# A change to a kernel

A Trainium2 kernel in raw Bass. Each change is traced through the code before it is run; then its result is given, and at the end why.

## The inputs

From the reference program:

~~~python
D_MODEL = 1024
BATCH = 1
SEQ = 2048
DEPTH = 2
DEC_BATCH = 1
DEC_SEQ = 512
PAST_LEN = 128
N_MIXERS = 2
EPS = 1e-6
N_MEM = 256
MEM_HEADS = 4
MEM_HDIM = 64
MEM_WIDTH = MEM_HEADS * MEM_HDIM
MLA_HEADS = 12
QK_NOPE = 64
QK_ROPE = 32
QK_HEAD = QK_NOPE + QK_ROPE
V_HEAD = 64
Q_LORA = 384
KV_LORA = 256
MLA_WIDTH = MLA_HEADS * V_HEAD
ROPE_BASE = 10000.0
Q_BLOCK = 128
CHUNK = 128
SG_GROUPS = 8
SG_WIDTH = 768
SG_GDIM = SG_WIDTH // SG_GROUPS
BRANCH = MLA_WIDTH + MEM_WIDTH
IN_A = Q_LORA + KV_LORA + QK_ROPE + MEM_WIDTH + BRANCH
IN_B = 2 * SG_WIDTH + MEM_WIDTH + BRANCH
N_A = (DEPTH + 1) // 2
N_B = DEPTH // 2
kernel_name = 'hybrid_mla_sgu_memory_encoder'
_drawn_inputs = setup_inputs
def setup_inputs(seed: int = 0) -> dict:
    key = jax.random.key(seed)
    ks = jax.random.split(key, 22)
    f = jnp.float32
    def nrm(k, shape, scale):
        return jax.random.normal(k, shape, f) * scale
    def gain(k, shape):
        return 1.0 + 0.02 * jax.random.normal(k, shape, f)
    return {
        'x_prompt': nrm(ks[0], (BATCH, SEQ, D_MODEL), 1.0),
        'x_sample': nrm(ks[1], (DEC_BATCH, DEC_SEQ, D_MODEL), 1.0),
        'mem_prompt': nrm(ks[2], (BATCH, N_MEM, D_MODEL), 1.0),
        'mem_sample': nrm(ks[3], (DEC_BATCH, N_MEM, D_MODEL), 1.0),
        'ln_g': gain(ks[4], (DEPTH, D_MODEL)),
        'w_in_a': nrm(ks[5], (N_A, D_MODEL, IN_A), D_MODEL ** -0.5),
        'a_qlat_g': gain(ks[6], (N_A, Q_LORA)),
        'a_kvlat_g': gain(ks[7], (N_A, KV_LORA)),
        'a_w_uq': nrm(ks[8], (N_A, Q_LORA, MLA_HEADS * QK_HEAD), Q_LORA ** -0.5),
        'a_w_ukv': nrm(ks[9], (N_A, KV_LORA, MLA_HEADS * (QK_NOPE + V_HEAD)), KV_LORA ** -0.5),
        'a_q_norm_g': gain(ks[10], (N_A, QK_HEAD)),
        'a_k_norm_g': gain(ks[11], (N_A, QK_HEAD)),
        'w_in_b': nrm(ks[12], (N_B, D_MODEL, IN_B), D_MODEL ** -0.5),
        'b_v_norm_g': gain(ks[13], (N_B, SG_WIDTH)),
        'b_w_s': nrm(ks[14], (N_B, SG_GROUPS, CHUNK, CHUNK), CHUNK ** -0.5),
        'b_bias': 1.0 + 0.1 * jax.random.normal(ks[15], (N_B, SG_GROUPS, CHUNK), f),
        'mem_norm_g': gain(ks[16], (DEPTH, D_MODEL)),
        'w_mem_kv': nrm(ks[17], (DEPTH, D_MODEL, 2 * MEM_WIDTH), D_MODEL ** -0.5),
        'mem_q_norm_g': gain(ks[18], (DEPTH, MEM_HDIM)),
        'mem_k_norm_g': gain(ks[19], (DEPTH, MEM_HDIM)),
        'w_out': nrm(ks[20], (DEPTH, BRANCH, D_MODEL), BRANCH ** -0.5),
    }
def setup_inputs(seed=0):
    import zlib
    import numpy as np
    out = dict(_drawn_inputs(seed))
    spreads = {}
    factors = {'ln_g': 4.082,
     'a_qlat_g': 8.0,
     'a_kvlat_g': 8.0,
     'a_q_norm_g': 8.0,
     'a_k_norm_g': 8.0,
     'b_v_norm_g': 8.0,
     'mem_norm_g': 8.0,
     'mem_q_norm_g': 8.0,
     'mem_k_norm_g': 8.0}
    for name, (base, spread) in spreads.items():
        noise = np.random.default_rng([zlib.crc32(name.encode()), seed]).standard_normal(out[name].shape)
        drawn = base * np.exp(spread * noise) if base else spread * noise
        out[name] = __import__('jax').numpy.asarray(drawn.astype(out[name].dtype))
    for name, factor in factors.items():
        out[name] = (out[name] * factor).astype(out[name].dtype)
    return out
~~~

## The kernel

This version passes the check below. Parts that the changes do not touch are left out, as marked.

~~~python
from contextlib import ExitStack
import numpy as np
import concourse.bass as bass
from concourse import mybir
ALU = mybir.AluOpType
ACT = mybir.ActivationFunctionType
AX = mybir.AxisListType
F32 = mybir.dt.float32
F32R = mybir.dt.float32r
P = 128
D = 1024
KD = D // P
PROMPT, SAMPLE, MEM = 2048, 512, 256
TOK = PROMPT + SAMPLE
TILES = TOK // P
PT_TILES = PROMPT // P
MEM_TILES = 2 * MEM // P
EPS = 1e-6
QL, KVL, RP, NOPE, VH, NH = 384, 256, 32, 64, 64, 12
QK = NOPE + RP
# ... lines 21 to 23 left out
MIX = 768
SGG, SGD = 8, 96
BLK = 512
def f32(ap):
    return ap.bitcast(F32)
# ... lines 29 to 36 left out
class Space:
# ... lines 38 to 46 left out
    def sb(self, name, shape, dt=F32):
        return self.ctx.enter_context(self.nc.sbuf_tensor(f"{self.name}_{name}", shape, dt, side=self.side))
    def ps(self, name, shape):
        return self.ctx.enter_context(self.nc.psum_tensor(f"{self.name}_{name}", shape, F32))
    def sem(self, name):
        self.sems.append(self.nc.alloc_semaphore(f"{self.name}_{name}"))
        return self.sems[-1]
def after(eng, sem, value):
    if not isinstance(value, int) or value > 0:
        eng.wait_ge(sem, value)
# ... lines 57 to 62 left out
class Plan:
# ... lines 64 to 73 left out
    def slot(self, n):
        at = n % self.slots * self.width
# ... lines 76 to 121 left out
class Tile:
    def __init__(self, j, u, by=0):
        a = u + by
        self.n, self.slot, self.half, self.known = j * 2 + a, a % 2, j + a // 2, isinstance(j, int)
    def within(self, tiles):
        return not self.known or 0 <= self.n < tiles
# ... lines 128 to 130 left out
class NormTranspose:
    SLOTS = 3
    def __init__(self, s, K, order, gains, hT, banks, used, lean=False, h=None, stored=None):
        self.K, self.order, self.gains, self.hT = K, order, gains, hT
        self.N = len(order)
        self.banks, self.used, self.lean = banks, used, lean
        self.at = {i: n for n, (i, _, _) in enumerate(order)}
# ... lines 138 to 140 left out
        self.junk = None if lean else s.sb("n_junk", [P, D])
# ... lines 142 to 154 left out
        return sum(1 for i, _, _ in self.order[:max(n, 0)] if i < TILES)
# ... lines 156 to 168 left out
    def square(self, act, n):
# ... lines 170 to 174 left out
        act.activation(out, self.x[:, n % 2, :], ACT.Square, scale=float(D) ** -0.5,
                       accum_out=self.ms[:, n % 2:n % 2 + 1]).then_inc(self.sq, 1)
# ... lines 177 to 185 left out
    def scale(self, dve, n):
# ... lines 187 to 214 left out
    def ready(self, pe, i):
        pe.wait_ge(self.lo_in, self.at[i] * 2 + 2)
    def part(self, i, a, k):
        return self.h[:, self.at[i] % self.slots, a, k * P:(k + 1) * P]
class HeadsAhead:
    STEPS = 5
# ... lines 221 to 226 stand in the diff
class KeysAhead:
    def __init__(self, s):
        self.k0 = s.sb("k0", [QK + 1, 2, TOK], F32R)
        self.q = s.sb("q", [QK + 1, 4, 2, BLK], F32R)
# ... lines 231 to 236 stand in the diff
                         qT[part * 4:(part + 1) * 4, head // 4, :, head % 4, a].rearrange("t d n -> d t n")
                         ).then_inc(self.q_load[quad], 16)
    def load_first(self, sp, kT, a, b):
        for n, sem in ((0, self.kh_load[0]), (1, self.kl_load[0])):
            sp.dma_start(f32(self.k0[0:QK, n, a * P:b * P]).rearrange("d (t n) -> d t n", n=P),
                         kT[a:b, 0, 0:QK, n, 0].rearrange("t p n -> p t n")).then_inc(sem, 16)
def latents(nc, K, A, plan, following, order, gains, hT, latT, kpe_all, ahead):
    QW, KW = QL, KVL + RP
    with Space(nc, "lat") as s:
# ... lines 246 to 252 stand in the diff
        st = s.sb("st", [P, 2, 2, QL + KVL], F32R)
        acc = [s.ps(f"acc{u}", [P, 2, BLK]) for u in range(2)]
        pt = s.ps("pt", [P, 2 * BLK])
        g_in, mm, sq, eps_in, rstd_in, normed, turned, hi_in, lo_in, kpe_in = (
            s.sem(n) for n in ("gains", "mm", "sq", "eps", "rstd", "normed", "turned", "hi", "lo", "kpe"))
# ... lines 258 to 265 left out
        with nc.Block() as block:
# ... lines 267 to 338 left out
            def _(act):
# ... lines 340 to 344 left out
                def square(i):
                    a = acc[i % 2]
                    act.wait_ge(mm, i + 1)
# ... lines 348 to 355 stand in the diff
                    after(act, stored[i % 2], (i // 2) * 16)
                    act.copy(st[:, i % 2, 0, :], pt[:, 0:QL + KVL]).then_inc(hi_in, 1)
                def step(i):
                    turned = list(norm.between(i, i + 1))
# ... lines 360 to 392 left out
            def _(dve):
# ... lines 394 to 400 left out
                def scale(i):
# ... lines 402 to 429 left out
def heads(nc, K, A, ahead, keys, latT, kpe_all, qT, kT, vS):
    G, HPG = 3, 4
    H = RP // 2
    QW, NW = NH * QK, NH * NOPE
    KB = QW // P // G
    with Space(nc, "hd") as s:
        w, lat, lat_in = ahead.w, ahead.lat, ahead.lat_in
        cosq = s.sb("cosq", [P, TILES, RP])
        sinq = s.sb("sinq", [P, TILES, RP])
        krope = s.sb("krope", [P, TILES, RP])
        tmpa = s.sb("tmpa", [P, TILES, RP])
        tmpb = s.sb("tmpb", [P, TILES, RP])
# ... lines 442 to 448 stand in the diff
        rstd = s.sb("rstd", [P, 2, NH])
        qn = s.sb("qn", [P, 2, NH, QK])
        kn = s.sb("kn", [P, 2, NH, QK])
        qs = s.sb("qs", [P, NH, QK])
        ks = s.sb("ks", [P, NH, NOPE])
        m1 = s.sb("m1", [P, NH, RP])
        m2 = s.sb("m2", [P, NH, RP])
        vst = s.sb("vst", [P, 2, NH, 2, VH], F32R)
        stq = s.sb("stq", [QK, G, HPG, 2, P], F32R)
        stk = s.sb("stk", [P, G, 2, KB, P], F32R)
# ... lines 459 to 476 stand in the diff
                def load_lat(t):
                    sp.dma_start(f32(lat[:, t.slot]), latT[bass.ds(t.n, 1)].rearrange(
                        "o p a n -> (o p) a n")).then_inc(lat_in[t.slot], 16)
                def store_q(t, c):
                    sp.wait_ge(q_lo, t.n * G + (c + 1))
                    sp.dma_start(qT[bass.ds(t.n, 1), c].rearrange("o d h a t -> (o d) (h a t)"),
                                 f32(stq[:, c]).rearrange("d h a t -> d (h a t)")).then_inc(q_st[c], 16)
# ... lines 484 to 497 left out
                def step(j, u):
                    t, t1, t2 = Tile(j, u), Tile(j, u, -1), Tile(j, u, -2)
# ... lines 500 to 504 left out
                    if Tile(j, u, 2).within(TILES):
                        sp.wait_ge(kv_mm, t.n + 1)
                        load_lat(Tile(j, u, 2))
                    if t1.within(TILES):
                        for c in range(G):
                            store_q(t1, c)
                    if t.n in (6, 10):
# ... lines 512 to 527 stand in the diff
                def turn_k(t, c):
                    if c == 0:
                        pe.wait_ge(k_sc, t.n + 1)
                        pe.wait_ge(k_rope, t.n + 1)
                    if c < 2:
                        pe.wait_ge(q_lo, t.n * G + (c + 2))
# ... lines 534 to 540 left out
                def turn_q(t, c):
                    if c == 0:
                        pe.wait_ge(q_rope, t.n + 1)
                    if c < 2:
                        after(pe, k_lo, t.n * G + (c - 1))
                    else:
                        pe.wait_ge(q_lo, t.n * G + 1)
# ... lines 548 to 553 stand in the diff
                        after(pe, q_out, t.n)
                        after(pe, q_sq, t.n)
                    for c in range(G):
                        if t.within(TILES):
                            for k in range(3):
                                cs = slice(c * HPG * QK, (c + 1) * HPG * QK)
                                m = product(pe, pq[:, c, 0:HPG * QK], lat[:, t.slot, 0, k * P:(k + 1) * P],
                                            lat[:, t.slot, 1, k * P:(k + 1) * P], w.hi["uq"][:, k, cs],
                                            w.lo["uq"][:, k, cs], k == 0, k == 2)
                            if c == G - 1:
# ... lines 564 to 569 stand in the diff
                        after(pe, v_lo, t.n)
                    for c in range(G):
                        if t.within(TILES):
# ... lines 573 to 576 left out
                                            lat[:, t.slot, 1, kk * P:(kk + 1) * P], w.hi["ukv"][:, k, cs],
                                            w.lo["ukv"][:, k, cs], k == 0, k == 1)
                            if c == G - 1:
# ... lines 580 to 585 stand in the diff
                run_tiles(DRAIN, step)
            @block.scalar
            def _(act):
                def copy_q(t, c):
                    act.wait_ge(q_turned, t.n * G + (c + 1))
                    if t.known and t.n == 0:
                        act.wait_ge(gains, 17)
                    after(act, q_st[c], t.n * 16)
                    act.activation(stq[:, c, :, 0], pt[1 - c % 2][0:QK], ACT.Copy,
                                   scale=gcol[:, 0:1]).then_inc(q_hi, 1)
# ... lines 596 to 602 left out
                def key_square(t):
                    act.wait_ge(kv_mm, t.n + 1)
                    after(act, k_red, t.n)
                    act.activation(sqk[:].rearrange("p (h n) -> p h n", h=NH), kv[:, :, 0:NOPE], ACT.Square,
                                   scale=float(QK) ** -0.5).then_inc(k_sq, 1)
# ... lines 608 to 620 left out
                def step(j, u):
                    t, t1, t2 = Tile(j, u), Tile(j, u, -1), Tile(j, u, -2)
# ... lines 623 to 640 left out
            def _(pool):
                gb = lambda n, a, b: graw[:, n:n + 1, a:b].broadcast_to([P, TILES, b - a])
# ... lines 643 to 661 stand in the diff
                                       ALU.pow).then_inc(q_rstd, 1)
                def query_rope(t):
                    pool.wait_ge(q_sc, t.n + 1)
                    if t.n == 0:
                        pool.wait_ge(made, 2)
# ... lines 667 to 672 left out
                    pool.tensor_tensor(m2[:, :, 0:H], x[:, :, H:RP], s0, ALU.mult).then_inc(q_m, 1)
                    pool.tensor_tensor(m2[:, :, H:RP], x[:, :, 0:H], s1, ALU.mult).then_inc(q_m, 1)
                    pool.wait_ge(q_m, t.n * 3 + 3)
                    pool.tensor_tensor(x, m1[:], m2[:], ALU.add).then_inc(q_rope, 1)
                def key_root(t):
                    pool.wait_ge(k_mean, t.n + 1)
                    pool.tensor_tensor(rstd[:, 1, :], mean[:, 1, :], K.mhalf[:, 0:NH],
# ... lines 680 to 685 stand in the diff
                                       krope[:, bass.ds(t.n, 1), :].broadcast_to([P, NH, RP]),
# ... lines 687 to 701 stand in the diff
                    dve.wait_ge(q_hi, t.n * G + (c + 1))
                    dve.scalar_tensor_tensor(stq[:, c, :, 1, :], pt[1 - c % 2][0:QK], gcol[:, 0:1],
                                             f32(stq[:, c, :, 0, :]), ALU.mult, ALU.subtract
                                             ).then_inc(q_lo, 1)
                def low_k(t, c):
# ... lines 707 to 712 stand in the diff
                                      pkv[:].rearrange("p g (h n) -> p (g h) n", h=HPG)[:, :, NOPE:],
                                      f32(vst[:, t.slot, :, 1, :]), ALU.subtract).then_inc(v_lo, 1)
                def key_mean(t):
                    dve.wait_ge(k_sq, t.n + 1)
                    dve.tensor_reduce(mean[:, 1, :], sqk[:].rearrange("p (h n) -> p h n", h=NH), AX.X,
                                      ALU.add).then_inc(k_red, 1)
                    dve.wait_ge(k_red, t.n + 1)
# ... lines 720 to 729 left out
                def query_mean(t):
                    dve.wait_ge(q_sq, t.n + 1)
                    dve.tensor_reduce(mean[:, 0, :], sqq[:].rearrange("p (h n) -> p h n", h=NH), AX.X,
                                      ALU.add).then_inc(q_red, 1)
                    dve.wait_ge(q_red, t.n + 1)
                    dve.tensor_scalar(mean[:, 0, :], mean[:, 0, :], EPS, 1.0, ALU.add,
                                      ALU.mult).then_inc(q_mean, 1)
                def query_scale(t):
                    dve.wait_ge(q_rstd, t.n + 1)
                    after(dve, q_turned, (t.n - 1) * G)
# ... lines 740 to 774 stand in the diff
    UNITS, ADDS, PIECES = 34, 29, 68
    LEAD = 22
    def __init__(self, n):
        self.n, self.head, self.part = n, n // self.PARTS, n % self.PARTS
        self.sample = self.part == self.PARTS - 1
        self.pairs = 2 if self.sample else 8
        self.pieces = 4 if self.sample else 16
        self.slot, self.quad, self.kv = n % 2, n % 4, self.head % 2
        self.half, self.turn = n // 2, n // 4
        self.g0 = self.head * self.UNITS + 8 * self.part
        self.sum0 = self.head * self.ADDS + 7 * self.part
        self.mx0 = self.head * self.PIECES + 16 * self.part
        self.tile0 = PT_TILES if self.sample else 0
        self.after_sample = n > 0 and self.part == 0
    def ahead(self, by):
        return Chunk(self.n + by)
    def exists(self):
        return 0 <= self.n < self.COUNT
def before(c, by):
    return Chunk(c.n - by)
def unit(g):
    head, rest = g // Chunk.UNITS, g % Chunk.UNITS
# ... lines 797 to 801 left out
def max_pieces(c, t):
    at = 2 * (c.g0 + t) + Chunk.LEAD
    head, rest = at // Chunk.PIECES, at % Chunk.PIECES
    ahead = Chunk(head * Chunk.PARTS + min(rest // 16, Chunk.PARTS - 1))
    return ahead, [at - ahead.mx0, at - ahead.mx0 + 1] if ahead.exists() else []
def attention(nc, K, keys, flow, mem_rows, qT, kT, vS, omix, sums_out):
    SCALE = float(QK) ** -0.5
    VL, VR = VH, 2 * VH + 33
    ROW_LO, ROW_HI = VH, 96
    KB = 3
    with Space(nc, "at") as s:
        kt, qt = (keys.k0, s.sb("k1", [QK + 1, 2, TOK], F32R)), keys.q
        v = s.sb("v", [P, 2, TILES, VR + 1], F32R)
        pick = s.sb("pick", [P, 98], F32R)
        ph = s.sb("ph", [P, 4, 2, BLK], F32R)
        pl = s.sb("pl", [P, 4, 2, BLK], F32R)
        acc = s.sb("acc", [P, 2, 2 * BLK])
# ... lines 819 to 826 stand in the diff
        ost = s.sb("ost", [VH, 2, BLK])
        sc = [s.ps(f"sc{u}", [P, 2, BLK]) for u in range(2)]
        o_hi = s.ps("o_hi", [P, BLK])
# ... lines 830 to 842 stand in the diff
        def key_pieces(head):
            first, last = head * QK, (head + 1) * QK
            for block in range(first // P, (last - 1) // P + 1):
# ... lines 846 to 852 stand in the diff
        def has_before(c):
            return c.n > 0
        def total_at(c):
            return 2 if before(c, 1).sample else 1
        def free_of_sum(c, t):
            if c.g0 + t < 4:
                return 0
            u, at = unit(c.g0 + t - 4)
            return u.sum0 + max(at, 1)
        with nc.Block() as block:
            @block.sync
            def _(sp):
                def load_q(c):
                    keys.load_q(sp, qT, c.head, c.part, c.quad)
                def load_k(head):
                    for a, sem in ((0, kh_load), (1, kl_load)):
                        for row0, block, p0, n in key_pieces(head):
                            sp.dma_start(f32(kt[head % 2][row0:row0 + n, a]).rearrange("d (t n) -> d t n", n=P),
                                         kT[:, block // KB, p0:p0 + n, a, block % KB].rearrange("t p n -> p t n")
                                         ).then_inc(sem[head % 2], 16)
                def load_v(head):
                    sp.dma_start(f32(v[:, head % 2, :, 0:2 * VH]),
# ... lines 875 to 885 stand in the diff
                    sp.wait_ge(low_in, c.n + 1)
                    sp.dma_start(sum_rows(c, 1), low[ROW_LO:ROW_LO + 1, c.slot, :]).then_inc(o_out[c.slot], 16)
                    if has_before(c):
                        sp.dma_start(sum_rows(before(c, 1), 0),
                                     low[ROW_HI:ROW_HI + 1, c.slot, :]).then_inc(o_out[c.slot], 16)
                    sp.wait_ge(o_in, c.n + 1)
# ... lines 892 to 900 stand in the diff
                    nxt = c.ahead(1)
                    if c.ahead(3).exists():
# ... lines 903 to 920 left out
                last = Chunk(Chunk.COUNT - 1)
                store(last)
                sp.wait_ge(low_in, last.n + 2)
                sp.dma_start(sum_rows(last, 0), low[ROW_HI:ROW_HI + 1, 1 - last.slot, :]
                             ).then_inc(o_out[1 - last.slot], 16)
            @block.tensor
            def _(pe):
# ... lines 928 to 934 stand in the diff
                    for b in range(2):
                        ks = slice((c.tile0 + 2 * t + b) * P, (c.tile0 + 2 * t + b + 1) * P)
                        pe.matmul(sc[g][:, b, :], kt[c.kv][:, 0, ks], qt[:, c.quad, 0, :], start=True,
                                  stop=False)
                        pe.matmul(sc[g][:, b, :], kt[c.kv][0:QK, 0, ks], qt[0:QK, c.quad, 1, :], start=False,
                                  stop=False)
                        m = pe.matmul(sc[g][:, b, :], kt[c.kv][0:QK, 1, ks], qt[0:QK, c.quad, 0, :],
                                      start=False, stop=True)
                    m.then_inc(scored, 1)
                def maximum(c, pieces):
                    for n in pieces:
                        if n == 0:
                            pe.wait_ge(q_load[c.quad], c.turn * 32 + 32)
                            pe.wait_ge(kh_load[c.kv], keys_loaded(c))
                        after(pe, mx_in, c.mx0 + (n - 1))
                        qn, kb = (n, c.part) if c.sample else (n // 4, n % 4)
                        pe.matmul(mxp[n % 2][:], qt[0:QK, c.quad, 0, qn * P:(qn + 1) * P],
                                  kt[c.kv][0:QK, 0, kb * BLK:(kb + 1) * BLK], start=True,
# ... lines 953 to 958 stand in the diff
                    g = (c.g0 + t) % 4
                    pe.wait_ge(p_lo, c.g0 + (t + 1))
                    first, last = t == 0, t == c.pairs - 1
# ... lines 962 to 967 left out
                    m.then_inc(valued, 1)
                def total(c, alone=False):
                    pe.wait_ge(tot_lo_in, c.n + 1)
                    pe.wait_ge(low_in, c.n + 1)
                    for n, part in enumerate((tot_hi, tot_lo)):
                        m = pe.matmul(o_lo[0:ROW_HI + 1, :], pick[:, 0:ROW_HI + 1], part[:, c.slot, :],
# ... lines 974 to 983 stand in the diff
                def step(c):
                    nxt, prev = c.ahead(1), before(c, 1)
# ... lines 986 to 1000 left out
                last = Chunk(Chunk.COUNT - 1)
# ... lines 1002 to 1004 left out
            def _(act):
# ... lines 1006 to 1035 left out
                last = Chunk(Chunk.COUNT - 1)
# ... lines 1037 to 1044 left out
            def _(pool):
# ... lines 1046 to 1062 left out
                def step(c):
                    prev = before(c, 1)
                    for t in range(c.pairs):
# ... lines 1066 to 1070 left out
                        if t > 0:
# ... lines 1072 to 1077 left out
                            pool.tensor_tensor(acc[:, c.slot, :],
                                               f32(ph[:, (g - 1) % 4]).rearrange("p b n -> p (b n)")
                                               if t == 1 else acc[:, c.slot, :], now,
# ... lines 1081 to 1098 stand in the diff
                total_lo(last)
                join(last)
            @block.vector
            def _(dve):
                def maxima(c, pieces):
                    for n in pieces:
                        dve.wait_ge(mx_mm, c.mx0 + (n + 1))
                        if n == 0:
                            after(dve, neg_in, c.n - 1)
                        dve.tensor_reduce(mx[:, c.slot, n:n + 1], mxp[n % 2][:], AX.X, ALU.max).then_inc(mx_in, 1)
                    if len(pieces) and pieces[-1] == c.pieces - 1:
                        dve.wait_ge(mx_in, c.mx0 + c.pieces)
                        if c.n >= 2:
                            dve.wait_ge(row_in[c.slot], c.half * 64)
                        dve.tensor_reduce(neg[:, c.slot, :], mx[:, c.slot, 0:c.pieces].rearrange("p (q n) -> p q n", q=4),
                                          AX.X, ALU.max, negate=True).then_inc(neg_in, 1)
                def low_of(c, t):
                    g = (c.g0 + t) % 4
                    dve.wait_ge(p_in, c.g0 + (t + 1))
                    after(dve, valued, c.g0 + (t - 3))
                    dve.tensor_tensor(pl[:, g], sc[g % 2][:], f32(ph[:, g]), ALU.subtract).then_inc(p_lo, 1)
                def halves(c):
# ... lines 1121 to 1127 stand in the diff
                        low_of(c, t)
                        if has_before(c) and t == 1:
# ... lines 1130 to 1138 left out
class Flow:
    def __init__(self, s):
        self.first, self.second, self.share = None, None, None
# ... lines 1142 to 1145 left out
        self.o_in = [[s.sem(f"o_in{n}{u}") for u in range(2)] for n in range(2)]
# ... lines 1147 to 1155 left out
    def load_gates(self, sp, layer, i, omix, sgT):
        u, ts, sem = i % 2, slice(i * P, (i + 1) * P), self.o_in[layer][i % 2]
        for view, src in zip(self.gate_views(u), (omix, sgT)):
            sp.dma_start(view, src[:, ts].rearrange("(k p) t -> p k t", p=P)).then_inc(sem, 16)
    def load_share(self, sp, i, inv_s, r):
        ts = slice(i * P, (i + 1) * P)
# ... lines 1162 to 1164 left out
    def wait_mixed(self, sp):
        last = Chunk(Chunk.COUNT - 1)
# ... lines 1167 to 1180 left out
class Spaced:
# ... lines 1182 to 1186 left out
    def of(tiles, k, width):
        per = D // width
        return tiles[:, k // per, (k % per) * width:(k % per + 1) * width]
def gate_memory(nc, K, plan, following, g_k, g_q, hT, flow, layer, mem_rows, omix, sgT, sums=None, inv_s=None):
    SC = float(MHD) ** -0.5
    TB = 2
# ... lines 1193 to 1197 left out
    with Space(nc, name) as s:
# ... lines 1199 to 1234 left out
        kv_mm, k_sq, k_red, k_mean, k_rstd, v_hi, v_lo, k_normed, k_turned, k_hi, k_lo = (
            s.sem(n) for n in ("kv_mm", "k_sq", "k_red", "k_mean", "k_rstd", "v_hi", "v_lo", "k_normed",
                               "k_turned", "k_hi", "k_lo"))
# ... lines 1238 to 1245 left out
        with nc.Block() as block:
# ... lines 1247 to 1305 left out
            def _(pe):
# ... lines 1307 to 1338 left out
                def gates(b, f, ks=range(KD)):
# ... lines 1340 to 1346 left out
                    for k in ks:
# ... lines 1348 to 1350 left out
                        last = product(pe, gate[m % 2][:, f % 2, :], w.hi["g"][:, k, fs], w.lo["g"][:, k, fs],
# ... lines 1352 to 1363 left out
                def scores(i):
                    group = i // PT_TILES
                    pe.wait_ge(ql, 2 * i + 2)
                    after(pe, exps, i * MH)
                    for n in range(MH):
                        pe.matmul(s_ps[:, n, :], q_both[:, n, :], M.k_hi[:, group, n, :], start=True, stop=False)
                        m = pe.matmul(s_ps[:, n, :], q_both[:, n, :], M.k_lo[:, group, n, :], start=False, stop=True)
                    m.then_inc(scored, 1)
# ... lines 1372 to 1378 left out
                def values(b, half):
                    group = TB * b // PT_TILES
                    if half == 0:
                        pe.wait_ge(plo, TB * (b + 1))
                    after(pe, o_in, 2 * b + half)
                    for n in range(2 * half, 2 * half + 2):
                        out = ot[:, (n % 2) * W:(n % 2 + 1) * W]
                        for c in range(2):
                            vt = M.v[:, group, c, n].rearrange("p a d -> p (a d)")
                            pe.matmul(out, vt, p_hi[:, 2 * n + c, :], start=c == 0, stop=False)
                            m = pe.matmul(out, vt, p_lo[:, 2 * n + c, :], start=False, stop=c == 1)
                    m.then_inc(valued, 1)
# ... lines 1391 to 1440 left out
            def _(act):
# ... lines 1442 to 1469 left out
                def q_round(i):
                    act.wait_ge(turned, i + 1)
                    after(act, scored, i)
                    for c in range(2):
                        act.activation(q_both[half_of(c), c::2, :], t_ps[half_of(c), :, :], ACT.Copy,
                                       scale=g[half_of(c), 0:1]).then_inc(qh, 1)
                def exp(i):
# ... lines 1477 to 1479 left out
                    for n in range(MH):
                        act.activation(e[:, i % 2, n, :], s_ps[:, n, :], ACT.Exp, bias=ntop[:, n:n + 1],
                                       scale=SC, accum_out=total[:, n:n + 1]).then_inc(exps, 1)
# ... lines 1483 to 1576 left out
                def maximum(i):
                    dve.wait_ge(scored, i + 1)
                    dve.tensor_reduce(top[:], s_ps[:], AX.X, ALU.max).then_inc(top_in, 1)
                    dve.wait_ge(top_in, i + 1)
                    after(dve, exps, i * MH)
                    dve.tensor_scalar(ntop[:], top[:], -SC, None, ALU.mult).then_inc(ntop_in, 1)
# ... lines 1583 to 1637 left out
        o_in = flow.o_in[layer]
# ... lines 1639 to 1766 left out
        junk = s.sb("junk", [P, MIX])
# ... lines 1768 to 1777 left out
        (g_in, gelu, sq, eps_in, rstd_in, normed, vh, vl, mixed, o_in, turned, copied) = (
            s.sem(n) for n in ("g_in", "gelu", "sq", "eps", "rstd_in", "normed", "vh", "vl", "mixed",
                               "o_in", "turned", "copied"))
# ... lines 1781 to 1975 left out
def build(nc, A):
# ... lines 1977 to 1981 left out
    kT = scratch("kT", [TILES, 3, P, 2, 3, P])
# ... lines 1983 to 2000 left out
    with Space(nc, "all") as s, ExitStack() as late, Space(nc, "flow") as s0:
# ... lines 2002 to 2019 left out
        with ExitStack() as early, Space(nc, "ka", side="right") as s3:
# ... lines 2021 to 2029 left out
            flow.first = late.enter_context(nc.sbuf_tensor("h_first", [P, 2, 2, D], F32R))
            second = late.enter_context(ExitStack())
            flow.second = second.enter_context(nc.sbuf_tensor("h_second0", [P, 2, 2, D], F32R))
            flow.share = second.enter_context(nc.sbuf_tensor("share", [P, MIX // P, P], F32))
# ... lines 2034 to 2044 left out
        flow.second = second.enter_context(nc.sbuf_tensor("h_second1", [P, 2, 2, D], F32R))
# ... lines 2046 to 2053 left out
    K.ones = s.sb("ones", [P, P])
    K.mhalf = s.sb("mhalf", [P, 32])
    K.eps = s.sb("eps", [P, 2])
    made = s.sem("made")
# ... lines 2058 to 2086 left out
    H = RP // 2
    swap = lambda g: np.concatenate([g[NOPE + H:], g[NOPE:NOPE + H]])
    one = np.ones(RP, np.float32)
    cos, sin = rope_tables()
# ... lines 2091 to 2117 left out
~~~

## The check

Each version is built for the chip and then run in the instruction-level simulator with its race detector on. The run must end, and the outputs must be finite and agree with the reference within bounds. A version can fail by a data race, a semaphore race, a deadlock, NaN or inf, wrong values, a read of memory that it has not written, or a refusal by the build. The simulator fills memory that was never written with NaN and refuses most reads of bytes that still belong to an earlier tile.

## Change 1, to the kernel above

~~~diff
--- before.py
+++ after.py
@@ -221,6 +221,7 @@
     def __init__(self, s, plan, following):
         self.w = Weights(s, plan, following)
         self.lat = s.sb("lat", [P, 2, 2, QL + KVL], F32R)
+        self.kpms = s.sb("kpms", [P, TILES])
         self.lat_in = [s.sem(f"lat{u}") for u in range(2)]
     def load(self, sp, u, rows):
         sp.dma_start(f32(self.lat[:, u]), rows).then_inc(self.lat_in[u], 16)
@@ -231,6 +232,25 @@
         self.q_load = [s.sem(f"q_load{u}") for u in range(4)]
         self.kh_load = [s.sem(f"kh_load{u}") for u in range(2)]
         self.kl_load = [s.sem(f"kl_load{u}") for u in range(2)]
+        self.mx = s.sb("mx", [P, 2, 16])
+        self.neg = s.sb("neg", [P, 2, 4], F32R)
+        self.ones_in, self.mx_mm, self.mx_in, self.neg_in = (s.sem(n) for n in ("ones", "mx_mm", "mx_in", "neg_in"))
+        self.row_in = [s.sem(f"row{u}") for u in range(2)]
+        self.v_out = [s.sem(f"v_out{u}") for u in range(2)]
+        self.q_st = [s.sem(f"q_st{c}") for c in range(3)]
+        self.k_st = [s.sem(f"k_st{c}") for c in range(3)]
+    def wait_stored(self, sp):
+        for u in range(2):
+            sp.wait_ge(self.v_out[u], 16 * TILES // 2)
+        for c in range(3):
+            sp.wait_ge(self.q_st[c], 16 * TILES)
+            sp.wait_ge(self.k_st[c], 16 * TILES)
+    def row(self, sp, n, slot, quad):
+        sp.wait_ge(self.neg_in, n + 1)
+        for b in range(4):
+            sp.dma_start(f32(self.q[QK:QK + 1, quad, 0, b * P:(b + 1) * P]),
+                         f32(self.neg[:, slot, b:b + 1]), allow_slow_non_contiguous=True
+                         ).then_inc(self.row_in[slot], 16)
     def load_q(self, sp, qT, head, part, quad):
         for a in range(2):
             sp.dma_start(f32(self.q[0:QK, quad, a]).rearrange("d (t n) -> d t n", n=P),
@@ -246,7 +266,7 @@
         w = Weights(s, plan, following)
         g = s.sb("g", [P, QL + KVL])
         ln = s.sb("ln", [P, 2, QL + KVL])
-        junk = s.sb("junk", [P, QL + KVL])
+        junk = s.sb("junk", [P, QL + KVL + RP])
         ms = s.sb("ms", [P, 2, 2])
         mse = s.sb("mse", [P, 2, 2])
         rstd = s.sb("rstd", [P, 2, 2])
@@ -348,8 +368,11 @@
                     after(act, sq, i * 2)
                     act.activation(junk[:, 0:QL], a[:, 0, 0:QL], ACT.Square, scale=float(QL) ** -0.5,
                                    accum_out=ms[:, i % 2, 0:1]).then_inc(sq, 1)
-                    act.activation(junk[:, QL:], a[:, 1, 0:KVL], ACT.Square, scale=float(KVL) ** -0.5,
+                    act.activation(junk[:, QL:QL + KVL], a[:, 1, 0:KVL], ACT.Square, scale=float(KVL) ** -0.5,
                                    accum_out=ms[:, i % 2, 1:2]).then_inc(sq, 1)
+                    after(act, kpe_in, i)
+                    act.activation(junk[:, QL + KVL:], a[:, 1, KVL:KW], ACT.Square, scale=float(QK) ** -0.5,
+                                   accum_out=ahead.kpms[:, i:i + 1])
                     act.copy(kpe_all[:, i, :], a[:, 1, KVL:KW]).then_inc(kpe_in, 1)
                 def round_hi(i):
                     act.wait_ge(turned, i + 1)
@@ -442,7 +465,7 @@
         graw = s.sb("graw", [P, 4, RP])
         graw_qk = s.sb("graw_qk", [QK, 2])
         gcol = s.sb("gcol", [QK, 1])
-        kpms = s.sb("kpms", [P, TILES])
+        kpms = ahead.kpms
         sqq = s.sb("sqq", [P, QW])
         sqk = s.sb("sqk", [P, NW])
         mean = s.sb("mean", [P, 2, NH])
@@ -459,18 +482,24 @@
         pq = s.ps("pq", [P, G, BLK])
         pkv = s.ps("pkv", [P, G, BLK])
         pt = [s.ps(f"pt{u}", [P, HPG, P]) for u in range(2)]
-        tabs, made, gains, q_mm, kv_mm, q_sq, k_sq, q_red, k_red, q_mean, k_mean, q_rstd, k_rstd = (
-            s.sem(n) for n in ("tabs", "made", "gains", "q_mm", "kv_mm", "q_sq", "k_sq", "q_red", "k_red",
+        tabs, made, squares, gains, q_mm, kv_mm, q_sq, k_sq, q_red, k_red, q_mean, k_mean, q_rstd, k_rstd = (
+            s.sem(n) for n in ("tabs", "made", "squares", "gains", "q_mm", "kv_mm", "q_sq", "k_sq", "q_red", "k_red",
                                "q_mean", "k_mean", "q_rstd", "k_rstd"))
         q_sc, k_sc, k_rope, q_m, q_rope, v_hi, v_lo, q_out, k_out = (
             s.sem(n) for n in ("q_sc", "k_sc", "k_rope", "q_m", "q_rope", "v_hi", "v_lo", "q_out", "k_out"))
         q_turned, k_turned, q_hi, k_hi, q_lo, k_lo = (
             s.sem(n) for n in ("q_turned", "k_turned", "q_hi", "k_hi", "q_lo", "k_lo"))
-        v_out = [s.sem(f"v_out{u}") for u in range(2)]
-        q_st = [s.sem(f"q_st{c}") for c in range(G)]
-        k_st = [s.sem(f"k_st{c}") for c in range(G)]
-        TABLES, K_TABLES = 4, 9
+        v_out, q_st, k_st = keys.v_out, keys.q_st, keys.k_st
+        TABLES, PART, PART_TABLES = 2, 2, 6
+        PARTS = TILES // PART
         DRAIN = 2
+        MAXIMA = sorted(range(16), key=lambda n: n % 4)
+        BESIDE = {(TILES - 1, "q", 0): 2, (TILES - 1, "q", 1): 2, (TILES - 1, "q", 2): 2, (TILES, "k", 0): 2,
+                  (TILES, "k", 1): 2, (TILES, "k", 2): 2, (TILES, "q", 0): 1, (TILES, "q", 1): 1, (TILES, "q", 2): 2}
+        def maxima_beside(n, of, c):
+            at = list(BESIDE).index((n, of, c)) if (n, of, c) in BESIDE else None
+            first = sum(list(BESIDE.values())[:at]) if at is not None else 0
+            return enumerate(MAXIMA[first:first + BESIDE.get((n, of, c), 0)], first)
         with nc.Block() as block:
             @block.sync
             def _(sp):
@@ -512,16 +541,12 @@
                         part = (t.n - 6) // 4
                         sp.wait_ge(q_st[0], 64 * (part + 1))
                         keys.load_q(sp, qT, 0, part, part)
-                    if t.n in (8, 12, 16):
-                        sp.wait_ge(k_st[0], 16 * (t.n - 4))
-                        keys.load_first(sp, kT, t.n - 8, t.n - 4)
+                    if t.n in (8, 12, 16, 19):
+                        last = (t.n + 1) // 4 * 4 - 4
+                        sp.wait_ge(k_st[0], 16 * last)
+                        keys.load_first(sp, kT, last - 4, last)
                 run_tiles(DRAIN, step)
-                for u in range(2):
-                    sp.wait_ge(v_out[u], 16 * TILES // 2)
-                for c in range(G):
-                    sp.wait_ge(q_st[c], 16 * TILES)
-                    sp.wait_ge(k_st[c], 16 * TILES)
-                keys.load_first(sp, kT, 12, TILES)
+                keys.row(sp, 0, 0, 0)
             @block.tensor
             def _(pe):
                 w.ready(pe, "ukv", 1)
@@ -548,6 +573,17 @@
                     for n in range(HPG):
                         m = pe.transpose(pt[1 - c % 2][0:QK, n, :], qn[:, t.slot, c * HPG + n, :], K.ident[:])
                     m.then_inc(q_turned, 1)
+                def maximum(n, of, c):
+                    for at, piece in maxima_beside(n, of, c):
+                        if at == 0:
+                            pe.wait_ge(q_out, TILES)
+                            pe.wait_ge(q_sq, TILES)
+                            pe.wait_ge(keys.q_load[0], 32)
+                        pe.wait_ge(keys.kh_load[0], 16 * (piece % 4 + 1))
+                        after(pe, keys.mx_in, at - 2)
+                        pe.matmul(pq[:, at % G, :], keys.q[0:QK, 0, 0, piece // 4 * P:(piece // 4 + 1) * P],
+                                  keys.k0[0:QK, 0, piece % 4 * BLK:(piece % 4 + 1) * BLK], start=True, stop=True
+                                  ).then_inc(keys.mx_mm, 1)
                 def queries(t, k_behind):
                     if t.within(TILES):
                         pe.wait_ge(lat_in[t.slot], t.half * 16 + 16)
@@ -564,6 +600,7 @@
                                 m.then_inc(q_mm, 1)
                         if k_behind.within(TILES):
                             turn_k(k_behind, c)
+                        maximum(t.n, "k", c)
                 def keys_values(t, q_behind):
                     if t.within(TILES):
                         after(pe, k_out, t.n)
@@ -580,6 +617,7 @@
                                 m.then_inc(kv_mm, 1)
                         if q_behind.within(TILES):
                             turn_q(q_behind, c)
+                        maximum(t.n, "q", c)
                 def step(j, u):
                     queries(Tile(j, u), Tile(j, u, -2))
                     keys_values(Tile(j, u), Tile(j, u, -1))
@@ -643,19 +681,22 @@
                 pool.wait_ge(tabs, 16 * 6)
                 pool.tensor_tensor(tmpa[:], cosq[:], gb(0, 0, RP), ALU.mult).then_inc(made, 1)
                 pool.tensor_tensor(tmpb[:], sinq[:], gb(1, 0, RP), ALU.mult).then_inc(made, 1)
-                def key_tables():
-                    pool.tensor_tensor(cosq[:], cosq[:], gb(2, 0, RP), ALU.mult).then_inc(made, 1)
-                    pool.tensor_tensor(sinq[:], sinq[:], gb(3, 0, RP), ALU.mult).then_inc(made, 1)
-                    pool.wait_ge(made, 4)
-                    pool.tensor_tensor(krope[:], kpe_all[:], cosq[:], ALU.mult).then_inc(made, 1)
-                    pool.wait_ge(made, 5)
-                    pool.tensor_tensor(cosq[:, :, 0:H], kpe_all[:, :, H:RP], sinq[:, :, 0:H],
+                def key_tables(part):
+                    ts, base = slice(part * PART, (part + 1) * PART), TABLES + part * PART_TABLES
+                    cos, sin, rope, pe_rows = cosq[:, ts], sinq[:, ts], krope[:, ts], kpe_all[:, ts]
+                    gains_of = lambda n: graw[:, n:n + 1, 0:RP].broadcast_to([P, PART, RP])
+                    pool.wait_ge(made, base)
+                    pool.tensor_tensor(cos, cos, gains_of(2), ALU.mult).then_inc(made, 1)
+                    pool.tensor_tensor(sin, sin, gains_of(3), ALU.mult).then_inc(made, 1)
+                    pool.wait_ge(made, base + 2)
+                    pool.tensor_tensor(rope, pe_rows, cos, ALU.mult).then_inc(made, 1)
+                    pool.wait_ge(made, base + 3)
+                    pool.tensor_tensor(cos[:, :, 0:H], pe_rows[:, :, H:RP], sin[:, :, 0:H],
                                        ALU.mult).then_inc(made, 1)
-                    pool.tensor_tensor(cosq[:, :, H:RP], kpe_all[:, :, 0:H], sinq[:, :, H:RP],
+                    pool.tensor_tensor(cos[:, :, H:RP], pe_rows[:, :, 0:H], sin[:, :, H:RP],
                                        ALU.mult).then_inc(made, 1)
-                    pool.wait_ge(made, 7)
-                    pool.tensor_tensor(krope[:], krope[:], cosq[:], ALU.add).then_inc(made, 1)
-                    pool.tensor_tensor(sinq[:], kpe_all[:], kpe_all[:], ALU.mult).then_inc(made, 1)
+                    pool.wait_ge(made, base + 5)
+                    pool.tensor_tensor(rope, rope, cos, ALU.add).then_inc(made, 1)
                 def query_root(t):
                     pool.wait_ge(q_mean, t.n + 1)
                     pool.tensor_tensor(rstd[:, 0, :], mean[:, 0, :], K.mhalf[:, 0:NH],
@@ -680,6 +721,7 @@
                                        ALU.pow).then_inc(k_rstd, 1)
                 def key_rope(t):
                     pool.wait_ge(k_rstd, t.n + 1)
+                    pool.wait_ge(made, TABLES + (t.n // PART + 1) * PART_TABLES)
                     after(pool, k_turned, (t.n - 1) * G)
                     rb = rstd[:, 1, :].rearrange("p (h o) -> p h o", o=1)
                     pool.tensor_tensor(kn[:, t.slot, :, NOPE:QK],
@@ -687,15 +729,21 @@
                                        rb.broadcast_to([P, NH, RP]), ALU.mult).then_inc(k_rope, 1)
                 def step(j, u):
                     t = Tile(j, u)
+                    if t.n == 0:
+                        key_tables(0)
                     query_root(t)
                     query_rope(t)
-                    if t.n == 0:
-                        key_tables()
+                    if t.n % 2 == 0 and t.n // 2 + 1 < PARTS:
+                        key_tables(t.n // 2 + 1)
                     key_root(t)
                     key_rope(t)
                 run_tiles(0, step)
+                pool.wait_ge(k_rope, TILES)
+                pool.memset(f32(keys.k0[QK:QK + 1, 0, :]), 1.0).then_inc(keys.ones_in, 1)
             @block.vector
             def _(dve):
+                dve.tensor_scalar(kpms[:], kpms[:], EPS, 1.0, ALU.add, ALU.mult).then_inc(squares, 1)
+                dve.wait_ge(squares, 1)
                 dve.wait_ge(gains, 16)
                 dve.tensor_tensor(gcol[:], graw_qk[:, 0:1], graw_qk[:, 1:2], ALU.mult).then_inc(gains, 1)
                 def low_q(t, c):
@@ -707,6 +755,11 @@
                     dve.wait_ge(k_hi, t.n * G + (c + 1))
                     dve.tensor_tensor(stk[:, c, 1, :, :], pt[c % 2][:, 0:KB], f32(stk[:, c, 0, :, :]),
                                       ALU.subtract).then_inc(k_lo, 1)
+                def maxima(n, of, c):
+                    for at, piece in maxima_beside(n, of, c):
+                        dve.wait_ge(keys.mx_mm, at + 1)
+                        dve.tensor_reduce(keys.mx[:, 0, piece:piece + 1], pq[:, at % G, :], AX.X, ALU.max
+                                          ).then_inc(keys.mx_in, 1)
                 def value_lo(t):
                     dve.wait_ge(v_hi, t.n + 1)
                     dve.tensor_tensor(vst[:, t.slot, :, 0, :],
@@ -740,35 +793,38 @@
                     dve.wait_ge(q_out, t.n + 1)
                     dve.tensor_tensor(qn[:, t.slot], qs[:], rstd[:, 0, :].rearrange("p (h o) -> p h o", o=1)
                                       .broadcast_to([P, NH, QK]), ALU.mult).then_inc(q_sc, 1)
-                def key_squares():
-                    dve.wait_ge(made, K_TABLES)
-                    dve.tensor_reduce(kpms[:], sinq[:], AX.X, ALU.add).then_inc(made, 1)
-                    dve.wait_ge(made, K_TABLES + 1)
-                    dve.tensor_scalar(kpms[:], kpms[:], 1.0 / QK, EPS, ALU.mult, ALU.add).then_inc(made, 1)
-                    dve.wait_ge(made, K_TABLES + 2)
                 def step(j, u):
                     t, t1, t2 = Tile(j, u), Tile(j, u, -1), Tile(j, u, -2)
                     if t1.within(TILES):
-                        if t1.known and t1.n == 0:
-                            key_squares()
+                        if t1.n == 0:
+                            value_lo(t1)
                         key_mean(t1)
                     if t2.within(TILES):
                         low_k(t2, 0)
-                    if t1.within(TILES):
+                    maxima(t.n, "k", 0)
+                    if t1.within(TILES) and t1.n > 0:
                         value_lo(t1)
                     if t2.within(TILES):
                         low_k(t2, 1)
+                        maxima(t.n, "k", 1)
                         low_k(t2, 2)
+                        maxima(t.n, "k", 2)
                     if t.within(TILES):
                         query_mean(t)
                     if t1.within(TILES):
                         low_q(t1, 0)
                         key_scale(t1)
+                        maxima(t.n, "q", 0)
                         low_q(t1, 1)
+                        maxima(t.n, "q", 1)
                         low_q(t1, 2)
                     if t.within(TILES):
                         query_scale(t)
+                    maxima(t.n, "q", 2)
                 run_tiles(DRAIN, step)
+                dve.wait_ge(keys.mx_in, 16)
+                dve.tensor_reduce(keys.neg[:, 0, :], keys.mx[:, 0, :].rearrange("p (q n) -> p q n", q=4), AX.X, ALU.max,
+                                  negate=True).then_inc(keys.neg_in, 1)
 class Chunk:
     PARTS = TOK // BLK
     COUNT = NH * PARTS
@@ -819,8 +875,7 @@
         tot = s.sb("tot", [P, 2, BLK])
         tot_hi = s.sb("tot_hi", [P, 2, BLK], F32R)
         tot_lo = s.sb("tot_lo", [P, 2, BLK], F32R)
-        mx = s.sb("mx", [P, 2, 16])
-        neg = s.sb("neg", [P, 2, 4], F32R)
+        mx, neg = keys.mx, keys.neg
         up = s.sb("up", [VH, BLK])
         half = s.sb("half", [VH, BLK])
         low = s.sb("low", [ROW_HI + 1, 2, BLK])
@@ -830,13 +885,13 @@
         o_lo = s.ps("o_lo", [P, BLK])
         mxp = [s.ps(f"mxp{u}", [P, BLK]) for u in range(2)]
         (const_in, scored, p_hi, p_in, p_lo, summed, folded, tot_hi_in, tot_lo_in, tot_mm,
-         valued, mx_mm, mx_in, neg_in, up_in, low_in, half_in, o_in) = (s.sem(n) for n in (
+         valued, up_in, low_in, half_in, o_in) = (s.sem(n) for n in (
              "const", "scored", "p_hi", "p_in", "p_lo", "summed", "folded", "tot_hi_in",
-             "tot_lo_in", "tot_mm", "valued", "mx_mm", "mx_in", "neg", "up_in", "low_in", "half_in",
+             "tot_lo_in", "tot_mm", "valued", "up_in", "low_in", "half_in",
              "o_in"))
         q_load, kh_load, kl_load = keys.q_load, keys.kh_load, keys.kl_load
         v_load = [s.sem(f"v_load{u}") for u in range(2)]
-        row_in = [s.sem(f"row{u}") for u in range(2)]
+        mx_mm, mx_in, neg_in, row_in = keys.mx_mm, keys.mx_in, keys.neg_in, keys.row_in
         o_out = flow.mixed_out
         def loaded(c):
             return (c.head // 2 + 1) * 16
@@ -846,7 +901,9 @@
                 a, b = max(first, block * P), min(last, (block + 1) * P)
                 yield a - first, block, a - block * P, b - a
         def keys_loaded(c):
-            first = 48 if c.head % 2 == 0 else 0
+            if c.head == 0 and not c.sample:
+                return 64
+            first = 64 if c.head % 2 == 0 else 0
             return first + 16 * sum(len(list(key_pieces(n))) for n in range(c.head % 2, c.head + 1, 2))
         def stored(c):
             return c.half * 48 - (16 if c.slot == 0 else 0)
@@ -875,11 +932,7 @@
                                  vS[:, head * (2 * VH):(head + 1) * (2 * VH)].rearrange("(t p) n -> p t n", p=P)
                                  ).then_inc(v_load[head % 2], 16)
                 def row(c):
-                    sp.wait_ge(neg_in, c.n + 1)
-                    for n in range(4):
-                        sp.dma_start(f32(qt[QK:QK + 1, c.quad, 0, n * P:(n + 1) * P]),
-                                     f32(neg[:, c.slot, n:n + 1]), allow_slow_non_contiguous=True
-                                     ).then_inc(row_in[c.slot], 16)
+                    keys.row(sp, c.n, c.slot, c.quad)
                 def sum_rows(c, which):
                     return sums_out[which, c.head:c.head + 1, c.part * BLK:(c.part + 1) * BLK]
                 def store(c):
@@ -892,9 +945,10 @@
                     dst = omix[c.head * VH:(c.head + 1) * VH, c.part * BLK:(c.part + 1) * BLK]
                     sp.dma_start(dst, ost[:, c.slot, :]).then_inc(o_out[c.slot], 16)
                 c0 = Chunk(0)
+                keys.wait_stored(sp)
                 load_v(0)
-                row(c0)
                 load_q(c0.ahead(2))
+                keys.load_first(sp, kT, 16, TILES)
                 load_k(1)
                 load_v(1)
                 def step(c):
@@ -928,7 +982,7 @@
                 def scores(c, t):
                     if t == 0:
                         pe.wait_ge(row_in[c.slot], c.half * 64 + 64)
-                        if c.part == 0:
+                        if c.part == 0 or c.n == Chunk.PARTS - 1:
                             pe.wait_ge(kl_load[c.kv], keys_loaded(c))
                     g = (c.g0 + t) % 2
                     after(pe, p_lo, c.g0 + (t - 1))
@@ -953,6 +1007,8 @@
                                   stop=True).then_inc(mx_mm, 1)
                 def value(c, t):
                     if t == 0:
+                        if not has_before(c):
+                            pe.wait_ge(const_in, 5)
                         pe.wait_ge(v_load[c.kv], loaded(c))
                         after(pe, half_in, c.n)
                         after(pe, low_in, c.n)
@@ -974,10 +1030,9 @@
                                       start=n == 0, stop=alone and n == 1)
                     m.then_inc(tot_mm, 1)
                 c0 = Chunk(0)
-                maximum(c0, range(c0.pieces))
+                pe.wait_ge(keys.ones_in, 1)
+                scores(c0, 0)
                 maximum(c0.ahead(1), range(Chunk.LEAD - 16))
-                pe.wait_ge(const_in, 6)
-                scores(c0, 0)
                 def finish_values(c):
                     for t in range(0 if c.sample else c.pairs - 1, c.pairs):
                         value(c, t)
@@ -1081,18 +1136,16 @@
                                                ALU.add).then_inc(summed, 1)
                         if has_before(c) and t == (3 if c.pairs == 8 else 1):
                             join(prev)
-                pool.memset(f32(kt[0][QK:QK + 1, 0, :]), 1.0).then_inc(const_in, 1)
+                pool.memset(f32(v[:, :, :, 2 * VH:2 * VH + 1]), 1.0).then_inc(const_in, 1)
                 pool.wait_ge(const_in, 1)
+                pool.memset(f32(v[:, :, :, 2 * VH + 1:VR + 1]), 0.0).then_inc(const_in, 1)
+                pool.wait_ge(const_in, 2)
+                pool.memset(f32(pick[:, 0:ROW_HI]), 0.0).then_inc(const_in, 1)
+                pool.wait_ge(const_in, 3)
+                pool.memset(f32(pick[:, ROW_HI:ROW_HI + 1]), 1.0).then_inc(const_in, 1)
+                pool.wait_ge(const_in, 4)
                 pool.memset(f32(kt[1][QK:QK + 1, 0, :]), 1.0).then_inc(const_in, 1)
-                pool.wait_ge(const_in, 2)
-                pool.memset(f32(v[:, :, :, 2 * VH:2 * VH + 1]), 1.0).then_inc(const_in, 1)
-                pool.wait_ge(const_in, 3)
-                pool.memset(f32(v[:, :, :, 2 * VH + 1:VR + 1]), 0.0).then_inc(const_in, 1)
-                pool.wait_ge(const_in, 4)
-                pool.memset(f32(pick[:, 0:ROW_HI]), 0.0).then_inc(const_in, 1)
                 pool.wait_ge(const_in, 5)
-                pool.memset(f32(pick[:, ROW_HI:ROW_HI + 1]), 1.0).then_inc(const_in, 1)
-                pool.wait_ge(const_in, 6)
                 run_chunks(pool, step)
                 last = Chunk(Chunk.COUNT - 1)
                 fold(last)
@@ -1121,7 +1174,6 @@
                     dve.wait_ge(up_in, c.n + 1)
                     after(dve, o_in, c.n)
                     dve.tensor_tensor(half[:], o_hi[0:VH, :], up[:], ALU.add).then_inc(half_in, 1)
-                maxima(Chunk(0), range(16))
                 maxima(Chunk(1), range(Chunk.LEAD - 16))
                 def step(c):
                     for t in range(c.pairs):
~~~

### Trace

1. Hunks in order.
- `HeadsAhead` gains `kpms` [P, 20].
- `KeysAhead` gains `mx`, `neg`, the semaphores `ones_in`, `mx_mm`, `mx_in`, `neg_in`, `row_in`, `v_out`, `q_st`, `k_st`, and the methods `wait_stored` and `row`.
- `latents`: `junk` widens by 32, and a third Square fills `kpms`.
- `heads`: a `BESIDE` schedule places chunk 0's 16 maxima in `pq`. `load_first` moves to t.n 8, 12, 16, 19. `wait_stored` leaves `heads`, and `row` enters it.
- PE and DVE gain the maxima.
- Pool splits the key tables in 10 parts and writes the ones row of `k0`.
- DVE drops `key_squares`, moves `value_lo(0)`, and writes `neg`.
- `attention`: aliases of the moved names, `keys_loaded` counts, load order, `const_in` 5 instead of 6, and chunk 0's maxima removed.

2. Who writes `kpms` before it is read? `ahead.kpms[:, i:i + 1]` is the accumulator of Square with scale QK^-0.5, giving sum(x²)/96. DVE then adds EPS in place and waits `squares` 1. The old value was sum/96+EPS, so the numbers agree. The Square carries no increment, but the `act.copy` behind it on the strict-FIFO ScalarE queue increments `kpe_in`, and `after(act, kpe_in, i)` orders the next use of the junk columns. Width is 640+32=672, in range.

3. Key tables. Part 0 has base 2: increments 3,4 | 5 | 6,7 | 8. Part 1 has base 8, and part 9 has base 56 and ends at 62. `key_rope(0)` waits 2+6=8, already issued. `key_rope(19)` waits 62; `key_tables(9)` is issued at t.n=16. Part 0's `wait_ge(made, 2)` keeps `cosq` and `sinq` intact until `tmpa` and `tmpb` have read them. GpSimd touches only SBUF here. These waits close it.

4. `BESIDE` by hand: counts 2,2,2,2,2,2,1,1,2 sum to 16. `MAXIMA` is 0,4,8,12,1,5,9,13,2,... At n=19 "q" 0: at=0,1 (pieces 0,4); "q" 1: at=2,3; "q" 2: at=4,5 (pieces 1,5). At n=20 "k": at 6 to 11. "q": 12, 13, then 14,15. Banks are at%3, and `mx_in >= at-2` means piece at-3 has been reduced. The bank is therefore free before reuse. Before at=0, `q_out` and `q_sq` reach 20, so `pq` has no reader left.

5. Can these waits cycle? DVE reduces at=0,1 after `low_q(18,0)`, whose transpose PE issues before the matmuls. Pieces 2,3 follow `low_q(18,1)` and 4,5 follow `query_scale(19)`, which needs `q_turned` 54, already reached. PE at=6 needs `mx_in` 4, at=7 needs 5; DVE reaches them at the end of step 19. The place of `q_out(19)` in ScalarE's step is left out, so nothing more is claimed there.

6. Does `kh_load[0]` name a particular DMA? SP issues `load_first(0,4)` at t.n=8, (4,8) at 12, (8,12) at 16, (12,16) at 19. Each gives +16 to `kh_load[0]` and +16 to `kl_load[0]`. Before each, SP waits `k_st[0]` at 64, 128, 192, 256. SP does not wait `kh_load[0]` between the issues. PE's first wait on it is
`pe.wait_ge(keys.kh_load[0], 16 * (piece % 4 + 1))`
at step 19: 16, later 32, 48, 64. The Trainium skill's DMA page says that completion is not FIFO per issuing engine, and that two DMAs in flight on one semaphore let the later one's engine completions fill the earlier count. If (0,4) and (4,8) could be in flight together, 16 could be made of increments of both, and the matmul could read columns 0 to 511 early. Does anything else order the first load? `q_load[0]` 32 covers other DMAs only. Not closed by what is traced here: possibly a wait that different increments can meet. Only the 64 wait is a full count.

7. The same on `kl_load[0]`. Nobody in `heads` waits on it. In `attention` SP issues `load_first(sp, kT, 16, TILES)`, a fifth +16, without waiting for 64. PE's `scores(c0, 0)` waits `kl_load[0]` at `keys_loaded` = 64 while that fifth load may be in flight. If the fourth load is still in flight when SP issues the fifth, the fifth's 16 increments can stand in for missing ones of the fourth. For `kh_load[0]` at 64 this does not arise, as PE passed 64 at at=12 in the earlier block. The old code waited 48+16=64 with exactly four loads issued, so it was a full count. The sample chunk waits 64+16=80, also full.

8. The removed `wait_stored`: the stores of tile 19 from `vst`, `stq`, `stk` may be in flight when the `heads` space closes. The moved wait holds SP only. Chunk 0's scores wait `ones_in`, `row_in` and `kl_load`, none of which counts a store. With an equal base, the printed sizes put `stq` near 62.7 to 75.0 KB and `pl` near 63.2 to 79.6 KB (10^3 bytes). DVE's `low_of(c0, 0)` writes `pl` with no wait on `q_st`. The calls of `heads` and `attention` are left out, so the overlap is not certain, but it is a second suspicion, a data race met later.

9. Pool constants: increments 1 to 5, PE waits 5 before the first `value`; the row of `kt[1]` is inside that count. `load_v` writes columns 0:128, the memsets 128 onwards: disjoint. The ones row of `k0` is covered by `ones_in` 1. `row` waits `neg_in` 1, and DVE writes `neg` after `mx_in` 16. Later counts start from `mx0` of chunk 1 = 16 and `neg_in` 1, so the removed `maxima(Chunk(0), ...)` is matched.

10. Operands: the matmuls use F32R in SBUF over 96 partitions, with 512 columns in one bank; the reductions read one PSUM input. Legal. Partition 96 starts a quadrant.

11. Weighing. The arithmetic, bank rotation and constants hold. The partial waits on `kh_load[0]` in step 6 come first, then the `kl_load[0]` wait at 64, then the possible reuse of staging bytes. Both semaphore suspicions rest on printed lines. The doubt is whether the detector counts same-queue DMA completions as ordered; the DMA page says they are not. The forecast is a semaphore race at the first partial `kh_load[0]` wait.

Verdict before the run: it fails with a semaphore race (chance of passing: 36 in 100).

### Result

The version passed the check. It also gave the right result on a Trainium2 chip.

## Why change 1 passed

A near version failed with a data race:

~~~text
RaceCondition: Serialization hazard (Pool instruction with Q7 core 6 writing SBUF partitions 96-111 then Pool instruction with Q7 core 0 writing SBUF partitions 96-111): the earlier instruction is Pool instruction #309 and engine Pool is only synchronized with Pool instructions through #308 when the current instruction issues; two Q7 cores both reading, or both writing, the same 16 SBUF partitions at the same time can corrupt data and hang the Pool engine (seen on trn2 hardware). Make the Pool engine wait for the earlier instruction's completion before it issues the current one.
Earlier instruction:
[cut]
~~~

From that version to this one:

~~~diff
--- before.py
+++ after.py
@@ -739,4 +739,5 @@
                     key_rope(t)
                 run_tiles(0, step)
+                pool.wait_ge(k_rope, TILES)
                 pool.memset(f32(keys.k0[QK:QK + 1, 0, :]), 1.0).then_inc(keys.ones_in, 1)
             @block.vector
~~~

The riskiest place is the ones row's memset, moved into `heads` behind the Pool loop. Pool's last instruction there is `key_rope(19)`, which writes `kn[:, t.slot, :, NOPE:QK]` from partition 0, so core 6 writes partitions 96-111. The memset of `keys.k0[QK:QK + 1, 0, :]` starts at partition 96. Cores are counted from the start partition, so core 0 takes it, and the message counts its block as 96-111. The operands are different tensors, yet two cores can write the same 16 partitions at once.

`pool.wait_ge(k_rope, TILES)` prevents this: `k_rope` rises once per tile and reaches 20 only when the last `key_rope` completes. The near version lacks only this line. Its message names core 6 and then core 0 on partitions 96-111, with Pool synchronized only through #308 when #309 is the earlier instruction. #309 is likely `key_rope(19)`; the cut text does not name the line. The rule comes from the message; the GPSIMD page supports it in that consecutive Pool instructions are no barrier between cores.

In the kernel before the change both ones-row memsets stood in `attention`, each followed by a `const_in` wait before the next memset. In the new order `kt[1]` has `pool.wait_ge(const_in, 4)` before it and 5 after it.

The trace in hindsight. Step 9 closed the ones row with "covered by `ones_in` 1", which concerns only its readers. It never compared the memset with its Pool neighbour `key_rope`, nor quoted `pool.wait_ge(k_rope, TILES)`. The printed QK = 96 and the `kn[:, t.slot...]` output show the differing start partitions.

Step 6 carried the forecast. Its arithmetic is right: four loads add 16 each to `kh_load[0]`, and PE waits for 16, 32, 48 and 64. It assumed that the check would report this. The check accepted it; the DMA page says that completion is not FIFO and that a shared count can be filled early. The page speaks of two DMAs in flight, while before each later load SP waits for `k_st[0]` counts that include stores issued after the load before. The passing version still has those partial waits and step 7's `kl_load[0]` wait at 64; one right chip result does not prove them safe on every timing.

Step 8's staging reuse stayed unproven: it assumed an equal base. The run reported no race. Step 5 says "Pieces 2,3" and "4,5" where it means positions; those pieces are 8,12 and 1,5. Step 4's "piece at-3" is likewise a position.

To carry over. When a Pool instruction is moved next to one with a different start partition, map both operands to Q7 cores from their own starts, and look for a wait on the earlier one's completion wherever different cores meet the same 16 partitions, even in different tensors.
